# A change to a kernel

A Trainium2 kernel in raw Bass. Each change is traced through the code before it is run; then its result is given, and at the end why.

## The inputs

From the reference program:

~~~python
D_MODEL = 1024
BATCH = 1
SEQ = 1024
DEPTH = 2
DEC_BATCH = 8
DEC_SEQ = 8
PAST_LEN = 8192
PAGE_SIZE = 128
HEAD_DIM = 64
A_WIDTH = D_MODEL // 4
B_WIDTH = D_MODEL // 2
C_WIDTH = D_MODEL - A_WIDTH - B_WIDTH
A_HEADS = A_WIDTH // HEAD_DIM
B_HEADS = B_WIDTH // HEAD_DIM
B_KV_HEADS = B_HEADS // 2
C_HEADS = C_WIDTH // HEAD_DIM
MIX_WIDTH = A_WIDTH + B_WIDTH + C_WIDTH
IDX_HEADS = 8
IDX_DIM = 64
TOPK_MAX = 256
Q_BLOCK = 128
ROT_DIM = HEAD_DIM // 4
ROPE_THETA = 500000.0
MLSTM_CHUNK = 64
DECAY_LORA = 64
AAA_LORA = 64
GATE_LORA = 128
RWKV_LN_EPS = 64e-5
NORM_EPS = 1e-6
D_FF = ((8 * D_MODEL + 767) // 768) * 256
A_SPLITS = (A_WIDTH, A_WIDTH, A_WIDTH, A_WIDTH, 2 * A_HEADS)
B_SPLITS = (B_WIDTH, B_KV_HEADS * HEAD_DIM, B_KV_HEADS * HEAD_DIM,
            IDX_HEADS * IDX_DIM, IDX_DIM, IDX_HEADS)
C_SPLITS = (C_WIDTH, C_WIDTH, C_WIDTH, DECAY_LORA, AAA_LORA, GATE_LORA)
A_PROJ = sum(A_SPLITS)
B_PROJ = sum(B_SPLITS)
C_PROJ = sum(C_SPLITS)
~~~

The reference program's inputs, by name, type and shape:

~~~text
x_prompt: float32 [1, 1024, 1024]
x_sample: float32 [8, 8, 1024]
cache_k: float32 [2, 640, 128, 4, 64]
cache_v: float32 [2, 640, 128, 4, 64]
cache_idx_k: float32 [2, 640, 128, 64]
state_mlstm_C: float32 [2, 8, 4, 64, 64]
state_mlstm_n: float32 [2, 8, 4, 64]
state_mlstm_m: float32 [2, 8, 4]
state_rwkv_shift: float32 [2, 8, 1024]
state_rwkv_S: float32 [2, 8, 4, 64, 64]
page_table: int32 [8, 64]
norm_mix: float32 [2, 1024]
w_in: float32 [2, 1024, 3664]
mlstm_gate_b: float32 [2, 8]
mlstm_norm: float32 [2, 256]
rwkv_mu: float32 [2, 1024]
rwkv_w0: float32 [2, 256]
rwkv_w2: float32 [2, 64, 256]
rwkv_a0: float32 [2, 256]
rwkv_a2: float32 [2, 64, 256]
rwkv_g2: float32 [2, 128, 256]
rwkv_k_k: float32 [2, 256]
rwkv_k_a: float32 [2, 256]
rwkv_r_k: float32 [2, 4, 64]
rwkv_ln_w: float32 [2, 256]
rwkv_ln_b: float32 [2, 256]
w_out: float32 [2, 1024, 1024]
norm_ffn: float32 [2, 1024]
w_gate: float32 [2, 1024, 2816]
w_up: float32 [2, 1024, 2816]
w_down: float32 [2, 2816, 1024]
norm_final: float32 [1024]
~~~

## The kernel

This version passes the check below. Parts that the changes do not touch are left out, as marked.

~~~python
from contextlib import ExitStack
import math
import numpy as np
import concourse.bass as bass
from concourse import mybir
F32 = mybir.dt.float32
U32 = mybir.dt.uint32
I32 = mybir.dt.int32
ALU = mybir.AluOpType
ACT = mybir.ActivationFunctionType
AX = mybir.AxisListType.X
P = 128
# ... lines 13 to 22 left out
HD = 64
# ... lines 24 to 64 left out
    def sem(self, name):
        s = self.nc.alloc_semaphore(name=f"{name}_{self.nc.next_id()}")
        self.sems.append(s)
        return s
# ... lines 69 to 78 left out
    def __init__(self, eng, sem, base=0):
        self.eng, self.sem, self.base, self.n = eng, sem, base, 0
# ... lines 81 to 105 left out
def stage_front(nc, l, io, sc, const):
# ... lines 107 to 132 left out
    with Stage(nc) as st:
# ... lines 134 to 179 left out
        (g_loaded, ws_loaded, angles, sumsq, root, normed, xT_psum, nT_ready, chunk_done, chunk_out, rotated, turned, turned_out, chain_s, fixed) = (st.sem(n) for n in (
# ... lines 181 to 190 left out
        with nc.Block() as block:
# ... lines 192 to 413 left out
            def _(act):
# ... lines 415 to 421 left out
                def turn_in(o):
                    t = ORDER[o]
                    act.wait_ge(xT_psum, 2 * o + 2)
                    act.activation(nT[:, 4:8, t * P:(t + 1) * P], pt[1][:, :, :], ACT.Copy).then_inc(nT_ready, 1)
                def evict(u):
# ... lines 427 to 432 left out
                    act.activation(pr[u % PR][:, 0:cw], pp[u % 2][:, 0:cw], ACT.Copy).then_inc(chunk_out, 1)
# ... lines 434 to 442 left out
                def copy_kt(J):
# ... lines 444 to 446 left out
                    act.activation(kt[J % 2][HD:P, :, :], pt[1][0:HD, :, :], ACT.Copy).then_inc(kt_r, 1)
# ... lines 448 to 471 left out
            def _(dve):
                chain = Chain(dve, chain_s)
# ... lines 474 to 636 left out
def stage_mlstm(nc, l, io, sc, const):
    H1 = HD + 1
    CHAINED = 21
    def group(seqs, W, tiles, row0, tag):
        G, L = seqs, W // seqs
        with Stage(nc) as st:
# ... lines 643 to 734 left out
            def body(i):
                S_ = st.sem
# ... lines 737 to 740 left out
                kw_r, st_p, chain_s, ms_r, rt_r, og_e, y_r = S_("kw_ready"), S_("state_psum"), S_("dve_chain"), S_("ms"), S_("root"), S_("og_exp"), S_("y_ready")
# ... lines 742 to 745 left out
                    def at(sem, n):
                        return next((m for s_, m in added if s_ is sem), 1) * t + n
# ... lines 748 to 751 left out
                with nc.Block() as block:
                    @block.sync
                    def _(sp):
# ... lines 755 to 758 left out
                        for t in range(T):
                            sp.wait_ge(y_r, t + 2)
# ... lines 761 to 766 left out
                    def _(pe):
                        def tile(t, b_):
                            at, a = counts(t), a_s[b_]
                            pe.wait_ge(y_r, t + 1)
# ... lines 771 to 824 left out
                    def _(act):
                        def tile(t, b_):
                            at, a = counts(t), a_s[b_]
                            act.wait_ge(y_r, t + 1)
                            act.wait_ge(qk_p, at(qk_p, 1))
                            act.activation(qk[:, :, :], pq[:, :, 0:W], ACT.Copy).then_inc(qk_r, 1)
# ... lines 831 to 846 left out
                    def _(dve):
                        def tile(t, b_):
                            at, a = counts(t), a_s[b_]
                            chain = Chain(dve, chain_s, CHAINED * t)
# ... lines 851 to 932 left out
                            dve.tensor_tensor(yo[b_][0:W, :], og[0:W, 1, :], h[0:W, :, :].rearrange("p h d -> p (h d)"), ALU.mult).then_inc(y_r, 1)
                            assert T == 1 or chain.n == CHAINED
                        dve.memset(yo[0][:, :], 0.0).then_inc(y_r, 1)
# ... lines 936 to 975 left out
def stage_rwkv(nc, l, io, sc, const):
    CHAINED = 30
    def group(seqs, W, tiles, row0, tag):
        G = seqs
        C = CHUNK if G == 1 else DT
        NC = W // C
        NG = 1 if G == 1 else G
        levels = int(math.log2(C))
        m_strict, m_incl = (STRICT64, INCL64) if G == 1 else (STRICT8, INCL8)
        with Stage(nc) as st:
# ... lines 986 to 1004 left out
            dc = st.sb("chunk_decay", [HD, CH, NC])
# ... lines 1006 to 1016 left out
            Y = st.sb("Yl", [P, CH, W])
            Mn = st.sb("Mn", [P, CH, W])
            U = st.sb("U", [P, CH, HD])
            Wv = st.sb("Wv", [P, CH, HD])
            GT = st.sb("GT", [HD, CH, W])
# ... lines 1022 to 1030 left out
            def hw(t, W_=W):
                return t[0:W_, 0:CH * W].rearrange("p (h t) -> p h t", h=CH)
            def hv(t, n=W):
                return t[0:n, 0:CH * HD].rearrange("p (h v) -> p h v", h=CH)
# ... lines 1035 to 1040 left out
            with nc.Block() as block:
# ... lines 1042 to 1056 left out
                def _(dve):
# ... lines 1058 to 1060 left out
                    else:
                        dve.memset(gm[:, :, :, :, :], 0.0).then_inc(copied, 1)
                        for bb in range(G):
                            dve.wait_ge(turned, bb + 1)
                            dve.tensor_copy(ST[:, :, bb, :], hv(bk[bb % 2], HD)).then_inc(copied, 1)
# ... lines 1066 to 1077 left out
            def body(i):
                S_ = st.sem
                shifted, lora_in, lora_p, lora_T, lora_o, g_out = (S_(n) for n in ("shifted", "lora_in", "lora_T_psum", "lora_T", "lora_out", "g_out"))
                z_r, sig_r, ld_r, cum_p, ce_r, exp_r, dc_p, dc_r = (S_(n) for n in ("z_ready", "sig_ready", "ld_ready", "cum_psum", "cum_excl", "exp_ready", "dc_psum", "dc_ready"))
                ss_r, nrm_r, til_r, tT_p, tT_r, prod, prod_r = (S_(n) for n in ("ss", "norm", "tilde", "tilde_T_psum", "tilde_T", "product", "product_out"))
                Mn_r, Y_p, Y_r, X_p, X_r = (S_(n) for n in ("level_mask", "Y_psum", "Y_ready", "X_psum", "X_ready"))
                U_p, U_r, W_p, W_r, sa_p, sa_r, S_p, S_r, y_p = (S_(n) for n in ("U_psum", "U_ready", "W_psum", "W_ready", "sa_psum", "sa_ready", "S_psum", "S_ready", "y_psum"))
                var_r, std_r, y_r, chain_s, msk_r = (S_(n) for n in ("var", "std", "y_ready", "dve_chain", "masked"))
                x_loaded, stored = ([st.sem(f"{n}{b}") for b in range(2)] for n in ("x_loaded", "stored"))
                added = ((lora_o, 2), (til_r, 4), (tT_p, 4), (tT_r, 4), (prod, 5), (prod_r, 5), (Mn_r, levels - 1), (Y_p, levels - 1), (Y_r, levels - 1),
                         (X_p, 2 * levels - 3), (X_r, 2 * levels - 1), (W_p, 2), (W_r, 2), (sa_p, NC), (sa_r, NC), (S_p, NC), (S_r, NC))
                def counts(t):
                    def at(sem, n):
                        return next((m for s_, m in added if s_ is sem), 1) * t + n
# ... lines 1092 to 1095 left out
                with nc.Block() as block:
                    @block.sync
                    def _(sp):
# ... lines 1099 to 1103 left out
                        for t in range(T):
                            sp.wait_ge(y_r, t + 2)
# ... lines 1106 to 1110 left out
                    def _(act):
                        def tile(t, b):
                            at, x = counts(t), xs[b]
                            act.wait_ge(y_r, t + 1)
                            act.wait_ge(shifted, at(shifted, 1))
                            act.activation(lg[:, 0, 0:HD], x[:, 3 * CW:3 * CW + HD], ACT.Tanh)
                            act.activation(lg[:, 0, HD:P], x[:, 3 * CW + HD:3 * CW + P], ACT.Copy)
                            act.activation(lg[:, 1, :], x[:, 3 * CW + P:C_PROJ], ACT.Sigmoid).then_inc(lora_in, 1)
                            act.wait_ge(lora_p, at(lora_p, 1))
                            act.activation(lT[:, :, :], bk[0][:, 0:2 * W].rearrange("p (a t) -> p a t", a=2), ACT.Copy).then_inc(lora_T, 1)
                            act.wait_ge(lora_o, at(lora_o, 2))
                            act.activation(gg[0:W, :], bk[2][0:W, 0:CW], ACT.Copy).then_inc(g_out, 1)
# ... lines 1123 to 1131 left out
                            act.activation(dc[:, :, :], bk[4][0:HD, 0:CH * NC].rearrange("p (h c) -> p h c", h=CH), ACT.Exp).then_inc(dc_r, 1)
                            for n, b_ in enumerate((5, 6, 7, 0)):
                                act.wait_ge(tT_p, at(tT_p, n + 1))
                                act.activation(tT[:, n, :, :], hw(bk[b_], HD), ACT.Copy).then_inc(tT_r, 1)
                            act.wait_ge(var_r, at(var_r, 1))
                            act.activation(sm[0:W, 5, :], sm[0:W, 4, :], ACT.Sqrt, bias=const["lneps"][0:W, 0:1], scale=1.0 / HD).then_inc(std_r, 1)
                        each_tile(act, tile)
                    @block.tensor
                    def _(pe):
                        def tile(t, b):
                            at, x = counts(t), xs[b]
                            pe.wait_ge(y_r, t + 1)
# ... lines 1144 to 1152 left out
                            which = masks[0:W, CHUNK_OF if G == 1 else SEQ_OF, 0:NC]
                            for hh in range(CH):
                                ins = pe.matmul(bk[4][0:HD, hh * NC:(hh + 1) * NC], ld[0:W, hh * HD:(hh + 1) * HD], which, start=True, stop=True)
# ... lines 1156 to 1167 left out
                            for j in range(1, levels):
                                pe.wait_ge(X_r, at(X_r, 2 * j))
                                pe.wait_ge(Mn_r, at(Mn_r, j))
                                for hh in range(CH):
                                    ins = pe.matmul(bk[7][0:W, hh * W:(hh + 1) * W], Mn[0:W, hh, :], X[0:W, hh, :], start=True, stop=True)
                                ins.then_inc(Y_p, 1)
                                pe.wait_ge(Y_r, at(Y_r, j))
                                if j == 1:
                                    pe.wait_ge(dc_r, at(dc_r, 1))
                                if j < levels - 1:
                                    for hh in range(CH):
                                        ins = pe.matmul(bk[0][0:W, hh * W:(hh + 1) * W], XT[0:W, hh, :], Y[0:W, hh, :], start=True, stop=True)
                                    ins.then_inc(X_p, 1)
                                for hh in range(CH):
                                    ins = pe.matmul(bk[4][0:W, hh * W:(hh + 1) * W], Y[0:W, hh, :], XT[0:W, hh, :], start=True, stop=True)
                                ins.then_inc(X_p, 1)
                            pe.wait_ge(prod_r, at(prod_r, 5))
# ... lines 1185 to 1187 left out
                            ins.then_inc(U_p, 1)
                            pe.wait_ge(X_r, at(X_r, 2 * levels - 1))
                            for hh in range(CH):
                                ins = pe.matmul(bk[3][0:HD, hh * W:(hh + 1) * W], til[0:W, 0, hh * HD:(hh + 1) * HD], XT[0:W, hh, :], start=True, stop=True)
                            ins.then_inc(W_p, 1)
                            pe.wait_ge(U_r, at(U_r, 1))
                            for hh in range(CH):
                                ins = pe.matmul(bk[2][0:W, hh * HD:(hh + 1) * HD], XT[0:W, hh, :], U[0:W, hh, :], start=True, stop=True)
                            ins.then_inc(W_p, 1)
                            pe.wait_ge(W_r, at(W_r, 2))
                            if G == 1:
                                for c in range(NC):
                                    cs = slice(c * C, (c + 1) * C)
                                    if c:
                                        pe.wait_ge(S_r, at(S_r, c))
                                    for hh in range(CH):
                                        ins = pe.matmul(bk[5][cs, hh * HD:(hh + 1) * HD], GT[:, hh, cs], ST[:, hh, 0, :], start=True, stop=True)
                                    ins.then_inc(sa_p, 1)
                                    for hh in range(CH):
                                        pe.matmul(bk[6][cs, hh * HD:(hh + 1) * HD], tT[:, 3, hh, cs], ST[:, hh, 0, :], start=True, stop=True)
                                    pe.wait_ge(sa_r, at(sa_r, c + 1))
# ... lines 1209 to 1212 left out
                                    ins.then_inc(S_p, 1)
                            else:
# ... lines 1215 to 1218 left out
                                ins.then_inc(sa_p, 1)
# ... lines 1220 to 1222 left out
                                pe.wait_ge(sa_r, at(sa_r, 1))
# ... lines 1224 to 1228 left out
                                ins.then_inc(S_p, 1)
# ... lines 1230 to 1232 left out
                            ins.then_inc(y_p, 1)
                        each_tile(pe, tile)
                    @block.vector
                    def _(dve):
                        def tile(t, b):
                            at, x = counts(t), xs[b]
                            chain = Chain(dve, chain_s, CHAINED * t)
# ... lines 1240 to 1272 left out
                            chain(dve.tensor_copy(LT[R_, :, :], hw(bk[1])))
                            dve.tensor_tensor(Mn[R_, :, :], LT[R_, :, :], mask4(LEVEL_ST + 1), ALU.mult).then_inc(Mn_r, 1)
                            chain(dve.tensor_tensor(XT[R_, :, :], LT[R_, :, :], mask4(LEVEL_ST), ALU.mult))
                            idb = ident[0:W, 0:W].unsqueeze(1).to_broadcast([W, CH, W])
                            dve.tensor_tensor(XT[R_, :, :], XT[R_, :, :], idb, ALU.add).then_inc(X_r, 1)
                            dve.wait_ge(prod, at(prod, 2))
                            chain(dve.tensor_tensor(X[R_, :, :], hw(bk[2]), mask4(LEVEL_TS), ALU.mult))
                            dve.tensor_tensor(X[R_, :, :], X[R_, :, :], idb, ALU.add).then_inc(X_r, 1)
                            for j in range(1, levels):
                                if j == 1:
                                    for n, (b_, mk) in enumerate(((3, m_strict), (5, m_incl), (6, m_incl))):
                                        dve.wait_ge(prod, at(prod, 3 + n))
                                        ins = dve.tensor_tensor(MT[R_, n, :, :], hw(bk[b_]), mask4(mk), ALU.mult)
                                        ins.then_inc(prod_r, 1 if n < 2 else 3)
                                dve.wait_ge(Y_p, at(Y_p, j))
                                dve.tensor_copy(Y[R_, :, :], hw(bk[7])).then_inc(Y_r, 1)
                                if j < levels - 1:
                                    dve.tensor_tensor(Mn[R_, :, :], LT[R_, :, :], mask4(LEVEL_ST + j + 1), ALU.mult).then_inc(Mn_r, 1)
                                    dve.wait_ge(X_p, at(X_p, 2 * j))
                                    dve.tensor_tensor(X[R_, :, :], hw(bk[0]), X[R_, :, :], ALU.add).then_inc(X_r, 1)
                                else:
                                    dve.wait_ge(X_p, at(X_p, 2 * j - 1))
                                dve.tensor_tensor(XT[R_, :, :], hw(bk[4]), XT[R_, :, :], ALU.add).then_inc(X_r, 1)
                            dve.wait_ge(U_p, at(U_p, 1))
                            dve.tensor_copy(U[R_, :, :], hv(bk[1])).then_inc(U_r, 1)
                            dve.wait_ge(W_p, at(W_p, 1))
                            dve.tensor_copy(GT[:, :, :], hw(bk[3], HD)).then_inc(W_r, 1)
                            dve.wait_ge(W_p, at(W_p, 2))
                            dve.tensor_copy(Wv[R_, :, :], hv(bk[2])).then_inc(W_r, 1)
                            dve.wait_ge(W_r, at(W_r, 2))
                            if G == 1:
                                for c in range(NC):
                                    cs = slice(c * C, (c + 1) * C)
                                    dve.wait_ge(sa_p, at(sa_p, c + 1))
                                    dve.tensor_tensor(sa[cs, :, :], bk[5][cs, 0:CW].rearrange("p (h v) -> p h v", h=CH), Wv[cs, :, :], ALU.add).then_inc(sa_r, 1)
                                    dve.wait_ge(S_p, at(S_p, c + 1))
                                    chain(dve.tensor_tensor(ST[:, :, 0, :], hv(bk[7], HD), ST[:, :, 0, :], ALU.add))
                                    dve.tensor_tensor(ST[:, :, 0, :], ST[:, :, 0, :], dc[:, :, c:c + 1].to_broadcast([HD, CH, HD]), ALU.mult).then_inc(S_r, 1)
                            else:
                                for k, src in enumerate((GT, tT[:, 3])):
# ... lines 1313 to 1317 left out
                                dve.wait_ge(sa_p, at(sa_p, 1))
                                dve.tensor_tensor(sa[R_, :, :], hv(bk[5]), Wv[R_, :, :], ALU.add).then_inc(sa_r, 1)
                                dve.wait_ge(sa_r, at(sa_r, 1))
# ... lines 1321 to 1324 left out
                                dve.wait_ge(S_p, at(S_p, 1))
# ... lines 1326 to 1328 left out
                            dve.wait_ge(y_p, at(y_p, 1))
                            chain(dve.tensor_copy(y[R_, :, :], hv(bk[6])))
                            chain(dve.tensor_tensor(y[R_, :, :], hv(bk[0]), y[R_, :, :], ALU.add))
# ... lines 1332 to 1336 left out
                            dve.tensor_reduce(sm[R_, 4, :], yq[R_, :, :], AX, ALU.add).then_inc(var_r, 1)
                            dve.wait_ge(std_r, at(std_r, 1))
# ... lines 1339 to 1345 left out
                            dve.tensor_tensor(yo[b][R_, :, :], y[R_, :, :], h4(gg[R_, :]), ALU.mult).then_inc(y_r, 1)
                            assert T == 1 or chain.n == CHAINED
                        dve.memset(yo[0][:, :, :], 0.0).then_inc(y_r, 1)
# ... lines 1349 to 1357 left out
            stored = st.sem("stored")
            with nc.Block() as block:
                @block.tensor
                def _(pe):
                    for bb in range(NG):
                        if bb >= 2:
                            pe.wait_ge(copied, bb - 1)
                        for k in range(CH):
                            ins = pe.transpose(bk[bb % 2][0:HD, k * HD:(k + 1) * HD], ST[:, k, bb, :], ident[0:HD, 0:HD])
                        ins.then_inc(turned, 1)
                @block.vector
                def _(dve):
                    for bb in range(NG):
                        dve.wait_ge(turned, bb + 1)
                        dve.tensor_copy(nat[:, bb, :, :], hv(bk[bb % 2], HD)).then_inc(copied, 1)
                @block.sync
                def _(sp):
                    sp.wait_ge(copied, NG)
                    for bb in range(NG):
                        sp.dma_start(layer(io[tag + "_rwkv_S"], l)[bb].rearrange("h v k -> v h k"), nat[:, bb]).then_inc(stored, 16)
                    sp.wait_ge(stored, 16 * NG)
    group(DB, NS, 1, SEQ, "s")
def interleave(*costs):
    done = [0.0] * len(costs)
    at = [0] * len(costs)
    total = [sum(c) for c in costs]
    order = []
    while any(n < len(c) for n, c in zip(at, costs)):
        w = min((w for w in range(len(costs)) if at[w] < len(costs[w])), key=lambda w: done[w] / total[w])
        done[w] += costs[w][at[w]]
        at[w] += 1
        order.append(w)
    return order
def walk(order, *strands):
    for w in order:
        next(strands[w])
    for s in strands:
        assert next(s, None) is None
# ... lines 1396 to 1402 stand in the diff
    wa2 = st.sb("wa2", [P, 2 * CW])
    g2 = st.sb("g2", [P, CW])
    ST = st.sb("ST", [HD, CH, HD])
    nat = st.sb("S_natural", [HD, CH, HD])
    xs = [st.sb(f"pc_tile{b}", [P, C_PROJ]) for b in range(2)]
    pvs = [st.sb(f"prev_tile{b}", [P, C_PROJ]) for b in range(2)]
    yo = [st.sb(f"y_out{b}", [P, CH, HD]) for b in range(2)]
    dl = st.sb("delta", [P, C_PROJ])
    lg = st.sb("lora_in", [P, 2, P])
    lT = st.sb("lora_T", [P, 2, W])
    sg = st.sb("sig", [P, 2, CW])
    zz = st.sb("z", [P, 2 * CW])
    ld = st.sb("log_decay", [P, CW])
    gg = st.sb("g_gate", [P, CW])
    ex = st.sb("expo", [P, 3, CW])
    ce = st.sb("cum_excl", [P, CW])
    dc = st.sb("chunk_decay", [HD, CH, NC])
    kk = st.sb("kk", [P, CW])
    tt = st.sb("tmp", [P, CW])
    ck = st.sb("k_new", [P, CW])
    sm = st.sb("small", [P, 10, CH])
    bon = st.sb("bonus", [P, CH])
    til = st.sb("tilde", [P, 4, CW])
    tT = st.sb("tilde_T", [HD, 4, CH, W])
    LT = st.sb("LT", [P, CH, W])
    MT = st.sb("M_T", [P, 3, CH, W])
    X = st.sb("X", [P, CH, W])
    XT = st.sb("XT", [P, CH, W])
    Y = st.sb("Yl", [P, CH, W])
    Mn = st.sb("Mn", [P, CH, W])
    U = st.sb("U", [P, CH, HD])
    Wv = st.sb("Wv", [P, CH, HD])
    GT = st.sb("GT", [HD, CH, W])
    sa = st.sb("sa", [P, CH, HD])
    y = st.sb("y", [P, CH, HD])
    yq = st.sb("y_sq", [P, CH, HD])
    ident, masks = const["ident"], const["masks"]
# ... lines 1440 to 1447 stand in the diff
    added = ((lora_o, 2), (til_r, 4), (tT_p, 4), (tT_r, 4), (prod, 5), (prod_r, 3), (Mn_r, levels - 1), (Y_p, levels - 1), (Y_r, levels - 1),
             (X_p, 2 * levels - 3), (X_r, 2 * levels - 1), (W_p, 2), (W_r, 2), (sa_p, NC), (sa_r, NC), (S_p, NC), (S_r, NC))
    def counts(t):
        def at(sem, n):
            return next((m for s_, m in added if s_ is sem), 1) * t + n
        return at
    def hw(t, n=P):
        return t[0:n, 0:CH * W].rearrange("p (h t) -> p h t", h=CH)
    def hv(t, n=P):
        return t[0:n, 0:CH * HD].rearrange("p (h v) -> p h v", h=CH)
    def mask4(k):
        return masks[:, k:k + 1, :].to_broadcast([P, CH, W])
    def sync(sp):
        def load(t):
            b = t % 2
            sp.dma_start(xs[b][:, :], sc["pc"][t * P:(t + 1) * P, :]).then_inc(x_loaded[b], 16)
            sp.dma_start(pvs[b][:, :], sc["prev"][t * P:(t + 1) * P, :]).then_inc(x_loaded[b], 16)
        one = lambda n: layer(io[n], l)[0, :] if len(io[n].shape) == 2 else layer(io[n], l).rearrange("a b -> (a b)")
        load(0)
        for dst, src in ((vec["mu"][:, :], "rwkv_mu"), (vec["wa0"][:, 0:CW], "rwkv_w0"), (vec["wa0"][:, CW:2 * CW], "rwkv_a0"),
                         (vec["k_k"][:, :], "rwkv_k_k"), (vec["k_a"][:, :], "rwkv_k_a"), (vec["r_k"][:, :], "rwkv_r_k"),
                         (vec["ln_w"][:, :], "rwkv_ln_w"), (vec["ln_b"][:, :], "rwkv_ln_b")):
            sp.dma_start(dst, all_rows(one(src))).then_inc(loaded, 16)
        sp.dma_start(g2[:, :], layer(io["rwkv_g2"], l)).then_inc(loaded, 16)
        sp.wait_ge(zeroed, 1)
        sp.dma_start(wa2[0:HD, 0:CW], layer(io["rwkv_w2"], l)).then_inc(loaded, 16)
        sp.dma_start(wa2[HD:P, CW:2 * CW], layer(io["rwkv_a2"], l)).then_inc(loaded, 16)
        load(1)
        for t in range(NT):
            for k in range(STEPS):
                if k == 2 and t:
                    sp.wait_ge(y_r, t)
                    sp.dma_start(sc["y"][(t - 1) * P:t * P, AW + BW:D], yo[(t - 1) % 2][:, :, :].rearrange("p h d -> p (h d)")).then_inc(stored[(t - 1) % 2], 16)
                    if t + 1 < NT:
                        load(t + 1)
                yield
        sp.wait_ge(y_r, NT)
        sp.dma_start(sc["y"][(NT - 1) * P:NT * P, AW + BW:D], yo[(NT - 1) % 2][:, :, :].rearrange("p h d -> p (h d)")).then_inc(stored[(NT - 1) % 2], 16)
        sp.wait_ge(S_nat, 1)
        sp.dma_start(layer(io["p_rwkv_S"], l)[0].rearrange("h v k -> v h k"), nat[:, :, :]).then_inc(S_stored, 16)
        sp.wait_ge(S_stored, 16)
        for b in range(2):
            sp.wait_ge(stored[b], 8 * NT)
        yield
    def scalar(act):
        for t in range(NT):
            at, x = counts(t), xs[t % 2]
            act.wait_ge(y_r, t)
            act.wait_ge(shifted, at(shifted, 1))
            act.activation(lg[:, 0, 0:HD], x[:, 3 * CW:3 * CW + HD], ACT.Tanh)
            act.activation(lg[:, 0, HD:P], x[:, 3 * CW + HD:3 * CW + P], ACT.Copy)
            act.activation(lg[:, 1, :], x[:, 3 * CW + P:C_PROJ], ACT.Sigmoid).then_inc(lora_in, 1)
            yield
            act.wait_ge(lora_p, at(lora_p, 1))
            act.activation(lT[:, :, :], bk[0][:, 0:2 * W].rearrange("p (a t) -> p a t", a=2), ACT.Copy).then_inc(lora_T, 1)
            yield
            act.wait_ge(z_r, at(z_r, 1))
            act.activation(sg[:, :, :].rearrange("p a n -> p (a n)"), zz[:, :], ACT.Sigmoid).then_inc(sig_r, 1)
            act.wait_ge(lora_o, at(lora_o, 2))
            act.activation(gg[:, :], bk[2][:, 0:CW], ACT.Copy).then_inc(g_out, 1)
            act.wait_ge(ss_r, at(ss_r, 1))
            act.activation(sm[:, 1, :], sm[:, 0, :], ACT.Sqrt).then_inc(nrm_r, 1)
            yield
            yield
            act.wait_ge(ce_r, at(ce_r, 1))
            act.activation(ex[:, 0, :], bk[3][:, 0:CW], ACT.Exp)
            act.activation(ex[:, 1, :], bk[3][:, 0:CW], ACT.Exp, scale=-1.0)
            act.activation(ex[:, 2, :], ce[:, :], ACT.Exp).then_inc(exp_r, 1)
            act.wait_ge(dc_p, at(dc_p, 1))
            act.activation(dc[:, :, :], bk[0][0:HD, 0:CH * NC].rearrange("p (h c) -> p h c", h=CH), ACT.Exp).then_inc(dc_r, 1)
            yield
            for n, b_ in enumerate((1, 2, 3, 0)):
                act.wait_ge(tT_p, at(tT_p, n + 1))
# ... lines 1521 to 1528 stand in the diff
            yield
            yield
        yield
    def tensor(pe):
        def each(out, lhs, rhs):
            for hh in range(CH):
                ins = pe.matmul(out(hh), lhs(hh), rhs(hh), start=True, stop=True)
            return ins
        for t in range(NT):
            at, x = counts(t), xs[t % 2]
            cols = lambda b_, n=P: lambda hh: bk[b_][0:n, hh * W:(hh + 1) * W]
            vals = lambda b_, n=P: lambda hh: bk[b_][0:n, hh * HD:(hh + 1) * HD]
            V = lambda hh: x[:, 2 * CW + hh * HD:2 * CW + (hh + 1) * HD]
            pe.wait_ge(y_r, t)
            pe.wait_ge(lora_in, at(lora_in, 1))
            for n in range(2):
                ins = pe.transpose(bk[0][:, n * W:(n + 1) * W], lg[:, n, :], ident[:, :])
            ins.then_inc(lora_p, 1)
            yield
            if t == 0:
                pe.wait_ge(loaded, 16 * N_LOADED)
            pe.wait_ge(lora_T, at(lora_T, 1))
            pe.matmul(bk[1][:, :], lT[:, 0, :], wa2[:, :], start=True, stop=True).then_inc(lora_o, 1)
            pe.matmul(bk[2][:, 0:CW], lT[:, 1, :], g2[:, :], start=True, stop=True).then_inc(lora_o, 1)
            yield
            yield
            pe.wait_ge(ld_r, at(ld_r, 1))
            pe.matmul(bk[3][:, 0:CW], masks[:, INCL64, :], ld[:, :], start=True, stop=True).then_inc(cum_p, 1)
            each(lambda hh: bk[0][0:HD, hh * NC:(hh + 1) * NC], lambda hh: ld[:, hh * HD:(hh + 1) * HD], lambda hh: masks[:, CHUNK_OF, 0:NC]).then_inc(dc_p, 1)
            yield
            yield
            for n, b_ in enumerate((1, 2, 3, 0)):
                pe.wait_ge(til_r, at(til_r, n + 1))
                if n == 1:
                    pe.wait_ge(g_out, at(g_out, 1))
                elif n == 3:
                    pe.wait_ge(dc_r, at(dc_r, 1))
                for hh in range(CH):
                    ins = pe.transpose(bk[b_][0:HD, hh * W:(hh + 1) * W], til[:, n, hh * HD:(hh + 1) * HD], ident[:, :])
                ins.then_inc(tT_p, 1)
                if n % 2:
                    yield
            pe.wait_ge(tT_r, at(tT_r, 4))
            for n, (b_, a_, c_) in enumerate(((1, 1, 0), (2, 0, 1), (3, 2, 0), (0, 1, 3), (1, 2, 3))):
                if n == 4:
                    pe.wait_ge(Mn_r, at(Mn_r, 1))
                each(cols(b_), lambda hh: tT[:, a_, hh, :], lambda hh: tT[:, c_, hh, :]).then_inc(prod, 1)
                if n in (1, 3, 4):
                    yield
            for j in range(1, levels):
                pe.wait_ge(X_r, at(X_r, 2 * j))
                pe.wait_ge(Mn_r, at(Mn_r, j))
# ... lines 1581 to 1586 stand in the diff
                yield
            pe.wait_ge(prod_r, at(prod_r, 3))
            each(vals(1), lambda hh: MT[:, 0, hh, :], V).then_inc(U_p, 1)
            pe.wait_ge(X_r, at(X_r, 2 * levels - 1))
            each(cols(3, HD), lambda hh: til[:, 0, hh * HD:(hh + 1) * HD], lambda hh: XT[:, hh, :]).then_inc(W_p, 1)
            yield
            pe.wait_ge(U_r, at(U_r, 1))
            each(vals(2), lambda hh: XT[:, hh, :], lambda hh: U[:, hh, :]).then_inc(W_p, 1)
            yield
            pe.wait_ge(W_r, at(W_r, 2))
            for c in range(NC):
                cs = slice(c * C, (c + 1) * C)
                if c or t:
                    pe.wait_ge(S_r, at(S_r, c))
                each(lambda hh: bk[1][cs, hh * HD:(hh + 1) * HD], lambda hh: GT[:, hh, cs], lambda hh: ST[:, hh, :]).then_inc(sa_p, 1)
                each(lambda hh: bk[0][cs, hh * HD:(hh + 1) * HD], lambda hh: tT[:, 3, hh, cs], lambda hh: ST[:, hh, :])
                yield
                pe.wait_ge(sa_r, at(sa_r, c + 1))
                for hh in range(CH):
                    pe.matmul(bk[3][0:HD, hh * HD:(hh + 1) * HD], til[cs, 1, hh * HD:(hh + 1) * HD], sa[cs, hh, :], start=True, stop=False)
                    ins = pe.matmul(bk[3][0:HD, hh * HD:(hh + 1) * HD], til[cs, 2, hh * HD:(hh + 1) * HD], x[cs, 2 * CW + hh * HD:2 * CW + (hh + 1) * HD], start=False, stop=True)
                ins.then_inc(S_p, 1)
                yield
            for hh in range(CH):
                pe.matmul(bk[2][:, hh * HD:(hh + 1) * HD], MT[:, 1, hh, :], sa[:, hh, :], start=True, stop=False)
                ins = pe.matmul(bk[2][:, hh * HD:(hh + 1) * HD], MT[:, 2, hh, :], V(hh), start=False, stop=True)
            ins.then_inc(y_p, 1)
            yield
            yield
            yield
            yield
        pe.wait_ge(S_r, NC * NT)
        pe.wait_ge(y_r, NT)
        for k in range(CH):
            ins = pe.transpose(bk[0][0:HD, k * HD:(k + 1) * HD], ST[:, k, :], ident[0:HD, 0:HD])
        ins.then_inc(S_turned, 1)
        yield
    def vector(dve):
# ... lines 1625 to 1631 left out
        for t in range(NT):
            at, b, x = counts(t), t % 2, xs[t % 2]
            chain = Chain(dve, chain_s, CHAINED * t)
# ... lines 1635 to 1645 left out
            dve.tensor_tensor(zz[:, :], bk[1][:, :], vec["wa0"][:, :], ALU.add).then_inc(z_r, 1)
            yield
            dve.wait_ge(sig_r, at(sig_r, 1))
            dve.tensor_scalar(ld[:, :], sg[:, 0, :], -math.exp(-0.5), None, ALU.mult).then_inc(ld_r, 1)
            dve.wait_ge(nrm_r, at(nrm_r, 1))
            chain(dve.tensor_scalar(sm[:, 2, :], sm[:, 1, :], 1e-12, None, ALU.max))
            chain(dve.reciprocal(sm[:, 3, :], sm[:, 2, :]))
            chain(dve.tensor_tensor(h4(kk[:, :]), h4(kk[:, :]), bc(sm[:, 3, :]), ALU.mult))
            yield
            dve.wait_ge(ld_r, at(ld_r, 1))
            dve.wait_ge(cum_p, at(cum_p, 1))
            dve.tensor_tensor(ce[:, :], bk[3][:, 0:CW], ld[:, :], ALU.subtract).then_inc(ce_r, 1)
            chain(dve.scalar_tensor_tensor(out=tt[:, :], in0=sg[:, 1, :], scalar=-1.0, in1=vec["k_a"][:, :], op0=ALU.add, op1=ALU.mult))
            chain(dve.scalar_tensor_tensor(out=ck[:, :], in0=tt[:, :], scalar=1.0, in1=x[:, CW:2 * CW], op0=ALU.add, op1=ALU.mult))
            chain(dve.tensor_tensor(zz[:, 0:CW], kk[:, :], sg[:, 1, :], ALU.mult))
            yield
            dve.wait_ge(exp_r, at(exp_r, 1))
            dve.scalar_tensor_tensor(out=til[:, 0, :], in0=kk[:, :], scalar=-1.0, in1=ex[:, 2, :], op0=ALU.mult, op1=ALU.mult).then_inc(til_r, 1)
            dve.tensor_tensor(til[:, 1, :], zz[:, 0:CW], ex[:, 1, :], ALU.mult).then_inc(til_r, 1)
            yield
            dve.tensor_tensor(til[:, 2, :], ck[:, :], ex[:, 1, :], ALU.mult).then_inc(til_r, 1)
            dve.tensor_tensor(til[:, 3, :], x[:, 0:CW], ex[:, 0, :], ALU.mult).then_inc(til_r, 1)
            yield
            dve.wait_ge(prod, at(prod, 1))
            chain(dve.tensor_copy(LT[:, :, :], hw(bk[1])))
            dve.tensor_tensor(Mn[:, :, :], LT[:, :, :], mask4(LEVEL_ST + 1), ALU.mult).then_inc(Mn_r, 1)
            chain(dve.tensor_tensor(XT[:, :, :], LT[:, :, :], mask4(LEVEL_ST), ALU.mult))
            dve.tensor_tensor(XT[:, :, :], XT[:, :, :], idb, ALU.add).then_inc(X_r, 1)
            yield
            dve.wait_ge(prod, at(prod, 2))
            chain(dve.tensor_tensor(X[:, :, :], hw(bk[2]), mask4(LEVEL_TS), ALU.mult))
            dve.tensor_tensor(X[:, :, :], X[:, :, :], idb, ALU.add).then_inc(X_r, 1)
            yield
            for n, (b_, mk) in enumerate(((3, STRICT64), (0, INCL64))):
                dve.wait_ge(prod, at(prod, 3 + n))
                dve.tensor_tensor(MT[:, n, :, :], hw(bk[b_]), mask4(mk), ALU.mult).then_inc(prod_r, 1)
            yield
            for j in range(1, levels):
                if j == 1:
# ... lines 1685 to 1691 stand in the diff
                if j < levels - 1:
                    dve.wait_ge(X_p, at(X_p, 2 * j - 1))
                    dve.tensor_tensor(X[:, :, :], hw(bk[3]), X[:, :, :], ALU.add).then_inc(X_r, 1)
                    dve.wait_ge(X_p, at(X_p, 2 * j))
                else:
# ... lines 1697 to 1709 stand in the diff
            yield
            dve.wait_ge(W_r, at(W_r, 2))
            for c in range(NC):
                cs = slice(c * C, (c + 1) * C)
                dve.wait_ge(sa_p, at(sa_p, c + 1))
                dve.tensor_tensor(sa[cs, :, :], bk[1][cs, 0:CW].rearrange("p (h v) -> p h v", h=CH), Wv[cs, :, :], ALU.add).then_inc(sa_r, 1)
                yield
                dve.wait_ge(S_p, at(S_p, c + 1))
                chain(dve.tensor_tensor(ST[:, :, :], hv(bk[3], HD), ST[:, :, :], ALU.add))
                dve.tensor_tensor(ST[:, :, :], ST[:, :, :], dc[:, :, c:c + 1].to_broadcast([HD, CH, HD]), ALU.mult).then_inc(S_r, 1)
# ... lines 1720 to 1726 stand in the diff
            chain(dve.tensor_scalar(sm[:, 7, :], sm[:, 6, :], -1.0 / HD, None, ALU.mult))
            chain(dve.tensor_tensor(y[:, :, :], y[:, :, :], bc(sm[:, 7, :]), ALU.add))
            yield
            chain(dve.tensor_tensor(dl[:, 0:CW].rearrange("p (h d) -> p h d", d=HD), y[:, :, :], y[:, :, :], ALU.mult))
            dve.tensor_reduce(sm[:, 4, :], h4(dl[:, 0:CW]), AX, ALU.add).then_inc(var_r, 1)
            yield
            dve.wait_ge(std_r, at(std_r, 1))
            chain(dve.reciprocal(sm[:, 8, :], sm[:, 5, :]))
            chain(dve.tensor_tensor(y[:, :, :], y[:, :, :], bc(sm[:, 8, :]), ALU.mult))
            chain(dve.tensor_tensor(y[:, :, :], y[:, :, :], h4(vec["ln_w"][:, :]), ALU.mult))
            chain(dve.tensor_tensor(y[:, :, :], y[:, :, :], h4(vec["ln_b"][:, :]), ALU.add))
            chain(dve.tensor_tensor(y[:, :, :], y[:, :, :], yq[:, :, :], ALU.add))
            dve.wait_ge(g_out, at(g_out, 1))
            if t >= 2:
                dve.wait_ge(stored[b], 16 * (t // 2))
            dve.tensor_tensor(yo[b][:, :, :], y[:, :, :], h4(gg[:, :]), ALU.mult).then_inc(y_r, 1)
            assert chain.n == CHAINED, chain.n
            yield
        dve.wait_ge(S_turned, 1)
        dve.tensor_copy(nat[:, :, :], hv(bk[0], HD)).then_inc(S_nat, 1)
        yield
    tile = [4.0, 2.0, 2.0, 2.0, 3.0, 2.0, 2.0, 3.5, 2.5, 2.5] + [2.5, 3.0] * (levels - 1) + [2.5, 2.5] + [2.0, 2.5] * NC + [2.5, 2.0, 2.0, 3.0]
    assert len(tile) == STEPS
    return tile * NT + [2.0], sync, scalar, tensor, vector
def dsa_strand(nc, st, l, io, sc, const, bk):
    FIRST = TOPK // P
    TOPPED = list(range(FIRST, NT))
    NTOP = len(TOPPED)
    BITS = 31
    width = lambda i: (i + 1) * P
    off = {i: sum(width(j) for j in TOPPED if j < i) for i in TOPPED}
    ALL = sum(width(i) for i in TOPPED)
    STRUCK = -3e38
    def seen(i):
        return [(c, min(512, width(i) - c)) for c in range(0, width(i), 512)]
    IDX = [(i, h) for i in TOPPED for h in range(IH)]
    HEADS = [(i, h) for i in range(NT) for h in range(BH)]
    LAG = 4
# ... lines 1765 to 1791 left out
    loaded, k_loaded, idx_p, idx_r, idx_used, s_p, s_r, mx_r, p_r, pt_p, pt_r, o_p, o_r, chain_s = (st.sem(n) for n in (
# ... lines 1793 to 1878 left out
    def scalar(act):
# ... lines 1880 to 1893 left out
        def turned(H, m):
# ... lines 1895 to 1900 left out
            act.activation(pT[H % 2][:, c0:c0 + cw], pt[:, 0:cw], ACT.Copy).then_inc(pt_r, 1)
# ... lines 1902 to 1919 left out
    def vector(dve):
        chain = Chain(dve, chain_s)
# ... lines 1922 to 2028 left out
        bk = [st.ps(f"bank{n}", [P, 512]) for n in range(8)]
# ... lines 2030 to 2049 left out
def stage_sample_attend(nc, l, io, sc, const):
# ... lines 2051 to 2061 left out
    with Stage(nc) as st:
# ... lines 2063 to 2086 left out
        S = [st.sb(f"S{b}", [P, NKEY]) for b in range(2)]
# ... lines 2088 to 2101 left out
        (loaded, t_loaded, zeroed, turned_c, parted, pick_r, found_p, found_u, k_ready, bias_p, q_r, kt_p, kt_r, qk, mx_r, e_r, pT_p, pd_r, v_used, o_p, y_r, chain_s) = (st.sem(n) for n in (
# ... lines 2103 to 2109 left out
        with nc.Block() as block:
            @block.sync
            def _(sp):
# ... lines 2113 to 2120 left out
                for g in range(QGROUPS):
                    sp.wait_ge(y_r, g + 1)
# ... lines 2123 to 2143 left out
            def _(pe):
# ... lines 2145 to 2181 left out
                def values(g):
# ... lines 2183 to 2189 left out
                    if g:
                        pe.wait_ge(y_r, g)
# ... lines 2192 to 2213 left out
            def _(act):
                def turn_in(g, q):
# ... lines 2216 to 2219 left out
                    act.activation(kt[n % 2][:, :, :], pt[n % 2][:, :, :], ACT.Copy).then_inc(kt_r, 1)
# ... lines 2221 to 2230 left out
            def _(dve):
                chain = Chain(dve, chain_s)
# ... lines 2233 to 2284 left out
                def finish(g):
# ... lines 2286 to 2292 left out
                    dve.tensor_scalar(o[b][:, :], osum[:, :], mx[b][:, 3:4], None, ALU.mult).then_inc(y_r, 1)
# ... lines 2294 to 2319 left out
def stage_mix_out(nc, l, io, sc, const, nT):
    with Stage(nc) as st:
# ... lines 2322 to 2331 left out
        w_loaded, g_loaded, yT_psum, yT_ready, mixed, x_new, sumsq, root, chain_s, normed, nT_psum, nT_ready, stored = (st.sem(n) for n in (
            "w_loaded", "g_loaded", "yT_psum", "yT_ready", "mixed", "x_new", "sumsq", "root", "dve_chain", "normed", "nT_psum", "nT_ready", "stored"))
        y_loaded, x_loaded = ([st.sem(f"{n}{t}") for t in range(TILES)] for n in ("y_loaded", "x_loaded"))
        with nc.Block() as block:
# ... lines 2336 to 2384 left out
            def _(act):
                def turn_in(t):
# ... lines 2387 to 2389 left out
                    act.activation(yT[t % 2][:, 4:8, :], pt[1][:, :, :], ACT.Copy).then_inc(yT_ready, 1)
# ... lines 2391 to 2395 left out
                def turn_out(t):
                    act.wait_ge(nT_psum, 2 * t + 2)
                    act.activation(nT[:, 4:8, t * P:(t + 1) * P], pt[3][:, :, :], ACT.Copy).then_inc(nT_ready, 1)
# ... lines 2399 to 2408 left out
            def _(dve):
                chain = Chain(dve, chain_s)
# ... lines 2411 to 2443 left out
FF_COLS = ((0, 512), (512, 512), (1024, 128))
def ffn_up(nc, l, io, sc, const, nT, w_down, wd_loaded):
    NC = len(FF_COLS)
    with Stage(nc) as st:
# ... lines 2448 to 2452 left out
        pg = [st.ps(f"pg{i}", [P, 512]) for i in range(NC)]
        pu = [st.ps(f"pu{i}", [P, 512]) for i in range(NC)]
        w_loaded = [st.sem(f"w_loaded{b}") for b in range(2)]
        gate_done, up_done, exped, gate_out, used, chain_s = (st.sem(n) for n in (
            "gate_done", "up_done", "exped", "gate_out", "used", "dve_chain"))
        stored = [st.sem(f"stored{b}") for b in range(2)]
        with nc.Block() as block:
            @block.sync
            def _(sp):
# ... lines 2462 to 2464 left out
                def store(b, f):
                    sp.wait_ge(used, NC * f + NC * (b + 2))
# ... lines 2467 to 2481 left out
            def _(pe):
                with pe.Fori(0, FT - 1, 2) as f:
                    for b in range(2):
                        pe.wait_ge(w_loaded[b], 16 * f + 32)
                        for n, (c0, cw) in enumerate(FF_COLS):
                            pe.wait_ge(used, NC * f + NC * b + n + 1)
# ... lines 2488 to 2492 left out
            def _(act):
                with act.Fori(0, FT - 1, 2) as f:
                    for m in range(2 * NC):
                        c0, cw = FF_COLS[m % NC]
                        act.wait_ge(gate_done, NC * f + m + 1)
                        act.wait_ge(used, NC * f + m + 2)
                        act.activation(e[m % 2][:, 0:cw], pg[m % NC][:, 0:cw], ACT.Exp, scale=-1.0).then_inc(exped, 1)
                        act.activation(gate[m % 2][:, 0:cw], pg[m % NC][:, 0:cw], ACT.Copy).then_inc(gate_out, 1)
            @block.vector
            def _(dve):
                dve.memset(sg[0][:, 0:1], 0.0).then_inc(used, NC)
                with dve.Fori(0, FT - 1, 2) as f:
                    chain = Chain(dve, chain_s, 9 * f)
                    for m in range(2 * NC):
                        c0, cw = FF_COLS[m % NC]
                        dve.wait_ge(exped, NC * f + m + 1)
                        chain(dve.tensor_scalar(sg[m % 2][:, 0:cw], e[m % 2][:, 0:cw], 1.0, None, ALU.add))
                        chain(dve.reciprocal(e[m % 2][:, 0:cw], sg[m % 2][:, 0:cw]))
                        dve.wait_ge(gate_out, NC * f + m + 1)
                        chain(dve.tensor_tensor(sg[m % 2][:, 0:cw], gate[m % 2][:, 0:cw], e[m % 2][:, 0:cw], ALU.mult))
                        dve.wait_ge(up_done, NC * f + m + 1)
                        dve.tensor_tensor(h[m // NC][:, c0:c0 + cw], pu[m % NC][:, 0:cw], sg[m % 2][:, 0:cw], ALU.mult).then_inc(used, 1)
# ... lines 2515 to 2578 left out
def stage_final(nc, io, sc, const):
    with Stage(nc) as st:
# ... lines 2581 to 2584 left out
        g_loaded, sumsq, root, chain_s, normed, stored = (st.sem(n) for n in ("g_loaded", "sumsq", "root", "dve_chain", "normed", "stored"))
        x_loaded = [st.sem(f"x_loaded{t}") for t in range(TILES)]
        with nc.Block() as block:
# ... lines 2588 to 2605 left out
            def _(dve):
                chain = Chain(dve, chain_s)
# ... lines 2608 to 2753 left out
~~~

## The check

Each version is built for the chip and then run in the instruction-level simulator with its race detector on. The run must end, and the outputs must be finite and agree with the reference within bounds. A version can fail by a data race, a semaphore race, a deadlock, NaN or inf, wrong values, a read of memory that it has not written, or a refusal by the build. The simulator fills memory that was never written with NaN and refuses most reads of bytes that still belong to an earlier tile.

## Change 1, to the kernel above

~~~diff
--- before.py
+++ after.py
@@ -1396,7 +1396,7 @@
 def rwkv_strand(nc, st, l, io, sc, const, bk):
     W, C, NC, levels = P, CHUNK, P // CHUNK, 6
     STEPS = 10 + 2 * (levels - 1) + 2 + 2 * NC + 1 + 3
-    CHAINED = 30
+    CHAINED = 29
     vec = {}
     for name, n in (("mu", C_PROJ), ("wa0", 2 * CW), ("k_k", CW), ("k_a", CW), ("r_k", CW), ("ln_w", CW), ("ln_b", CW)):
         vec[name] = st.sb("v_" + name, [P, n])
@@ -1440,8 +1440,8 @@
     (loaded, zeroed, shifted, lora_in, lora_p, lora_T, lora_o, g_out, z_r, sig_r, ld_r, cum_p, ce_r, exp_r, dc_p, dc_r, ss_r, nrm_r, til_r, tT_p, tT_r, prod, prod_r) = (st.sem(n) for n in (
         "rw_loaded", "rw_zeroed", "shifted", "lora_in", "lora_T_psum", "lora_T", "lora_out", "g_out", "z_ready", "sig_ready", "ld_ready", "cum_psum", "cum_excl", "exp_ready", "dc_psum", "dc_ready",
         "ss", "norm", "tilde", "tilde_T_psum", "tilde_T", "product", "product_out"))
-    (Mn_r, Y_p, Y_r, X_p, X_r, U_p, U_r, W_p, W_r, sa_p, sa_r, S_p, S_r, y_p, var_r, std_r, y_r, chain_s, S_turned, S_nat, S_stored) = (st.sem(n) for n in (
-        "level_mask", "Y_psum", "Y_ready", "X_psum", "X_ready", "U_psum", "U_ready", "W_psum", "W_ready", "sa_psum", "sa_ready", "S_psum", "S_ready", "y_psum", "var", "std", "rw_y_ready", "rw_dve_chain",
+    (Mn_r, Y_p, Y_r, X_p, X_r, U_p, U_r, W_p, W_r, sa_p, sa_r, S_p, S_r, y_p, y0_r, var_r, std_r, y_r, chain_s, S_turned, S_nat, S_stored) = (st.sem(n) for n in (
+        "level_mask", "Y_psum", "Y_ready", "X_psum", "X_ready", "U_psum", "U_ready", "W_psum", "W_ready", "sa_psum", "sa_ready", "S_psum", "S_ready", "y_psum", "y_copied", "var", "std", "rw_y_ready", "rw_dve_chain",
         "S_turned", "S_natural", "S_stored"))
     x_loaded, stored = ([st.sem(f"rw_{n}{b}") for b in range(2)] for n in ("x_loaded", "stored"))
     N_LOADED = 11
@@ -1521,8 +1521,26 @@
                 act.activation(tT[:, n, :, :], hw(bk[b_], HD), ACT.Copy).then_inc(tT_r, 1)
                 if n % 2:
                     yield
-            for k in range(3 + 2 * (levels - 1) + 2 + 2 * NC + 1):
+            for k in range(3):
                 yield
+            for j in range(1, levels):
+                act.wait_ge(Y_p, at(Y_p, j))
+                act.activation(Y[:, :, :], hw(bk[2]), ACT.Copy).then_inc(Y_r, 1)
+                yield
+                yield
+            act.wait_ge(U_p, at(U_p, 1))
+            act.activation(U[:, :, :], hv(bk[1]), ACT.Copy).then_inc(U_r, 1)
+            act.wait_ge(W_p, at(W_p, 1))
+            act.activation(GT[:, :, :], hw(bk[3], HD), ACT.Copy).then_inc(W_r, 1)
+            yield
+            act.wait_ge(W_p, at(W_p, 2))
+            act.activation(Wv[:, :, :], hv(bk[2]), ACT.Copy).then_inc(W_r, 1)
+            yield
+            for k in range(2 * NC):
+                yield
+            act.wait_ge(S_p, at(S_p, NC))
+            act.activation(y[:, :, :], hv(bk[0]), ACT.Copy).then_inc(y0_r, 1)
+            yield
             yield
             act.wait_ge(var_r, at(var_r, 1))
             act.activation(sm[:, 5, :], sm[:, 4, :], ACT.Sqrt, bias=const["lneps"][:, 0:1], scale=1.0 / HD).then_inc(std_r, 1)
@@ -1581,6 +1599,8 @@
                 each(cols(2), lambda hh: Mn[:, hh, :], lambda hh: X[:, hh, :]).then_inc(Y_p, 1)
                 yield
                 pe.wait_ge(Y_r, at(Y_r, j))
+                if j == 1:
+                    pe.wait_ge(prod_r, at(prod_r, 2))
                 if j < levels - 1:
                     each(cols(3), lambda hh: XT[:, hh, :], lambda hh: Y[:, hh, :]).then_inc(X_p, 1)
                 each(cols(0), lambda hh: Y[:, hh, :], lambda hh: XT[:, hh, :]).then_inc(X_p, 1)
@@ -1685,7 +1705,6 @@
                     dve.wait_ge(prod, at(prod, 5))
                     dve.tensor_tensor(MT[:, 2, :, :], hw(bk[1]), mask4(INCL64), ALU.mult).then_inc(prod_r, 1)
                 dve.wait_ge(Y_p, at(Y_p, j))
-                dve.tensor_copy(Y[:, :, :], hw(bk[2])).then_inc(Y_r, 1)
                 if j < levels - 1:
                     dve.tensor_tensor(Mn[:, :, :], LT[:, :, :], mask4(LEVEL_ST + j + 1), ALU.mult).then_inc(Mn_r, 1)
                 yield
@@ -1697,13 +1716,7 @@
                     dve.wait_ge(X_p, at(X_p, 2 * j - 1))
                 dve.tensor_tensor(XT[:, :, :], hw(bk[0]), XT[:, :, :], ALU.add).then_inc(X_r, 1)
                 yield
-            dve.wait_ge(U_p, at(U_p, 1))
-            dve.tensor_copy(U[:, :, :], hv(bk[1])).then_inc(U_r, 1)
-            dve.wait_ge(W_p, at(W_p, 1))
-            dve.tensor_copy(GT[:, :, :], hw(bk[3], HD)).then_inc(W_r, 1)
-            yield
-            dve.wait_ge(W_p, at(W_p, 2))
-            dve.tensor_copy(Wv[:, :, :], hv(bk[2])).then_inc(W_r, 1)
+            yield
             chain(dve.tensor_tensor(tt[:, :], x[:, 0:CW], ck[:, :], ALU.mult))
             chain(dve.tensor_tensor(tt[:, :], tt[:, :], vec["r_k"][:, :], ALU.mult))
             chain(dve.tensor_reduce(bon[:, :], h4(tt[:, :]), AX, ALU.add))
@@ -1720,7 +1733,7 @@
                 yield
             chain(dve.tensor_tensor(yq[:, :, :], h4(x[:, 2 * CW:3 * CW]), bc(bon[:, :]), ALU.mult))
             dve.wait_ge(y_p, at(y_p, 1))
-            chain(dve.tensor_copy(y[:, :, :], hv(bk[0])))
+            dve.wait_ge(y0_r, at(y0_r, 1))
             chain(dve.tensor_tensor(y[:, :, :], hv(bk[2]), y[:, :, :], ALU.add))
             yield
             chain(dve.tensor_reduce(sm[:, 6, :], y[:, :, :], AX, ALU.add))
~~~

### Trace

1. The hunks in order.
- Strand constant: `CHAINED` goes 30 to 29.
- Semaphores: `y0_r` ("y_copied") is added after `y_p` and before `var_r`, in both the name tuple and the string tuple.
- Scalar strand: the run of 20 bare yields is replaced by copies bank 2 to `Y` (`Y_r`), bank 1 to `U` (`U_r`), bank 3 to `GT`, bank 2 to `Wv` (`W_r` both), and bank 0 to `y` (`y0_r`).
- Tensor strand: at j == 1 a wait for `prod_r` 2 is added after the `Y_r` wait.
- Vector strand: the `Y` copy goes; the `U`, `GT`, `Wv` copies go with waits `U_p` 1, `W_p` 1, `W_p` 2; one yield stays. The chained `y` copy becomes a wait on `y0_r`.

2. Step counts. `STEPS` = 10 + 10 + 2 + 4 + 1 + 3 = 30. The scalar strand had 7 yields through `tT`, then 20, then 1 and 2 more: 30. Now it has 7 + 3 + 2·5 + 1 + 1 + 4 + 1 + 1 + 2 = 30. The vector strand swaps one yield for one yield. Neither the `STEPS` assertion nor `walk`'s exhaustion test is upset.

3. Chain count. Among the removed vector instructions only `chain(dve.tensor_copy(y...))` was chained; `Y`, `U`, `GT`, `Wv` used plain `then_inc`. So 30 − 1 = 29, and both `Chain(dve, chain_s, CHAINED * t)` and the final assertion follow the same constant.

4. Could the engines block each other? Steps are numbered from 0 within a tile.
- PE issues `Y_p` for j=1 in step 10 after `X_r` 2 (vector step 8). ACT copies in step 10. PE waits `Y_r` in step 11, and `prod_r` 2 comes from vector step 9. Vector adds to X and XT in step 11; PE needs them in step 12. The middle trip j=3 is steps 14/15 and the last, j=5, steps 18/19, with the same direction.
- Step 20: PE gives `U_p` and `W_p` 1, needing `prod_r` 3 (vector step 10) and `X_r` 11 (step 19); ACT then gives `U_r` and `W_r` 1. Step 21: PE waits `U_r`, gives `W_p` 2; ACT gives `W_r` 2. Vector waits for it in step 22.
- Step 26: ACT waits `S_p` 2, issued by PE in step 25; vector waits `y0_r` in step 26.
Every new wait looks to an earlier step, or to PE's part of the same step that does not need the waiter. Both strands are emitted by one `order`, so these edges add no backward one. The attention strand's own waits are mostly left out.

5. Does removing the vector `Y` copy expose banks 0 and 3 at j=1? Products n=2 and n=3 sit in banks 3 and 0 and are read by the `MT` 0 and 1 instructions. `Y_r` used to come from the vector engine after those reads; now it comes from ACT and says nothing of them. The added `pe.wait_ge(prod_r, at(prod_r, 2))` stands before both the bank 3 and bank 0 matmuls. Values: 3t+2, so 2 on tile 0 and 23 on tile 7. All three increments per tile are vector instructions on a strict FIFO queue, in order n=0, 1, 2; only the second can bring the count there. That line is exactly the replacement.

6. Bank 2. X reads product 1 there before `X_r` 2, which PE awaits ahead of the j=1 write. At j=2 PE has already waited `Y_r` 1, hence ACT's read is over. W's second product writes bank 2 after `Y_r` 5, and `y_p` writes it after `W_r` 2, which covers the `Wv` copy. No two engines meet in this bank.

7. Banks 1 and 3. `MT` 2 reads bank 1; `U_p` matmuls wait for `prod_r` 3. ACT's `U` read ends at `U_r`, awaited in step 21, before the `sa_p` write in step 22. Bank 3's last X read is X_r 9 at j=4, covered by the `X_r` 10 wait at j=5; the `GT` copy is covered by `W_r` 2 before the S matmuls. Vector's `MT` 2 read of bank 1 may run beside ACT's read of bank 2: different banks.

8. Is bank 0 complete when ACT copies it? The c=1 matmuls into bank 0 carry no increment, but the `S_p` matmuls follow them, and the Trainium skill's TensorE page states that MATMULs start and complete in program order. So `S_p` at 2t+2 implies both halves, partitions 0–63 and 64–127, are in. Meanwhile PE writes bank 2 and vector reads bank 3. The next PE write to bank 0, in tile t+1, waits `y_r` t+1, whose producing instruction stands behind vector's `y0_r` wait. After the last tile, `pe.wait_ge(y_r, NT)` precedes the S transposes into bank 0. That covers the read.

9. Destination buffers.
- `Y` at j is overwritten after `Y_p` j, and PE's matmuls reading the old `Y` come before that one.
- `U`, `GT`, `Wv`, `y` of the previous tile: ACT began tile t with `act.wait_ge(y_r, t)`. The vector instruction behind that count follows the `y_p` wait and the chained reads of `y`, so all earlier readers are done.
- Tile 0 reads none of them before writing: PE uses `Y` after `Y_r`, `U` after `U_r`, `GT` after `W_r` 2; vector uses `Wv` after `W_r` 2 and `y` after `y0_r` 1.
The in-place add on `y` waits `y_p` and `y0_r`, and the chain orders what follows.

10. Did the removed vector waits protect something else? `Mn` is rewritten after the kept `Y_p` j wait. XT's adds keep their `X_p` waits (2j, or 9 at j=5). XT in tile t+1 is rewritten long after `y_p`. The bonus chain in step 21 touches `tt`, `ck`, `bon`, `x` and `vec`, none of them belonging to the moved copies. `yq` is vector's own.

11. Counts. `Y_p` and `Y_r` advance 5 per tile, `W_r` 2, `S_p` 2, `U_p`, `U_r`, `y0_r` 1; `added` lists the multiples and defaults the rest to 1. Each semaphore whose producer moved now has ACT as its only incrementer, in FIFO order, so no threshold can be met by another increment.

12. Legality. ACT may read PSUM and write SBUF. `hw(bk[3], HD)` is [64, 4, 128], matching `GT`; `hv(bk[1])` is [128, 4, 64], matching `U`; `hw(bk[2])` spans 512 columns, one bank. Plain Copy is used in this strand already. One more semaphore is a small addition against the 256 on the core, of which some are reserved, though the stage total is not printed.

13. Weighing. The riskiest spot is PE overwriting banks 3 and 0 at j=1 without vector's old `Y_r`; the `prod_r` 2 wait closes it. The second is the `y` copy of bank 0, closed by `S_p` NC, `y0_r` and `y_r`. Values are the same fp32 copies on another engine. The forecast is that the version passes; what remains open is only unseen attention-strand coupling.

Verdict before the run: it passes the check (chance of passing: 93 in 100).

### Result

The version passed the check. It also gave the right result on a Trainium2 chip.

## Why change 1 passed

A near version failed with a data race:

~~~text
PsumBankConflict: PSUM bank conflict (core 0): PE WRITE(bank3_7536) and the earlier DVE READ(bank3_7536) both use PSUM bank 3, partitions 0-31, and nothing orders them: the earlier instruction is DVE instruction #1329 and engine PE is only synchronized with DVE instructions through #1323.
Prior Instruction I-11884 : DVE TensorTensor wait:S[product_7608]>=8 out=[dt.float32@M_T_7576_set:[[1536, 128], [1, 512]]] in=[dt.float32@bank3_7536_set:[[512, 128], [1, 512]], dt.float32@c_masks_set+256:[[4096, 128], [0, 4], [1, 128]]] op=AluOpType.mult  update:S[product_out_7609]++1
[cut]
~~~

From that version to this one:

~~~diff
--- before.py
+++ after.py
@@ -1600,4 +1600,6 @@
                 yield
                 pe.wait_ge(Y_r, at(Y_r, j))
+                if j == 1:
+                    pe.wait_ge(prod_r, at(prod_r, 2))
                 if j < levels - 1:
                     each(cols(3), lambda hh: XT[:, hh, :], lambda hh: Y[:, hh, :]).then_inc(X_p, 1)
~~~

The easiest place to break was bank 3 at j = 1. The two `MT` masks (n = 0, 1) read products out of banks 3 and 0 on the vector engine. The tensor strand then overwrites the same banks with `each(cols(3), ...)` and `each(cols(0), ...)`.

In the kernel before the change `Y_r` came from `dve.tensor_copy(Y[:, :, :], hw(bk[2]))`, issued on the vector engine after those reads, so `pe.wait_ge(Y_r, at(Y_r, j))` covered them. Once `act.activation(Y[:, :, :], hw(bk[2]), ACT.Copy)` raises `Y_r`, that wait by itself no longer covers those vector reads. In this strand PE's latest vector wait at j = 1 is then `X_r` at 2j, raised before the masks.

The near version lacks only the `prod_r` wait. Its message names the vector read of bank3 waiting for product >= 8, which is 5·1 + 3: the n = 0 mask of the second tile. PE was ordered only through DVE #1323, the read being #1329. The PE write is likely the j = 1 `cols(3)` matmul. A bank 0 conflict without the wait was not run separately.

`pe.wait_ge(prod_r, at(prod_r, 2))` needs 3t + 2, reached only by the second mask, so both reads are done. The rule, from the message and the Trainium skill's PSUM page, is that two engines on one bank and quadrant must be ordered.

The trace in hindsight. The forecast was right. Step 5 decided it: it asked what `Y_r` had protected besides `Y`, and closed banks 3 and 0 with the `prod_r` wait. Its values recount: 3t + 2 gives 2 on tile 0 and 23 on tile 7. The 30 steps, the 29 chained instructions, `X_r` 9, 10 and 11 and the step numbers in step 4 also hold.

One sentence of step 4 is false: it says that every new wait looks to an earlier step or to PE's part of the same step. The vector strand's wait on `y0_r` in step 26 looks to ACT's part of that same step. It does no harm, because ACT's copy waits there only for `S_p`, which PE issues in step 25, and so needs nothing from the vector strand's step 26. 

Step 4 left the attention strand's waits open because most are not printed; the pass settles that no deadlock arises there in the simulator, and the chip run gave the right result. The semaphore total in step 12 was likewise unprinted, and the build accepted it.

To carry over. When a copy out of PSUM moves to another engine, list what else its completion semaphore vouched for: reads of other banks issued earlier on the old engine must be covered by another wait, already there or added, or by a draining barrier of both engines, before the tensor engine rewrites those banks.
